# A change to a kernel

A Trainium2 kernel in raw Bass. Each change is traced through the code before it is run; then its result is given, and at the end why.

## The inputs

From the reference program:

~~~python
D_MODEL = 1024
BATCH = 1
SEQ = 512
DEPTH = 2
DEC_BATCH = 1
DEC_SEQ = 32
PAST_LEN = 1024
CHUNK = 64
N_A_LAYERS = DEPTH // 2
N_B_LAYERS = DEPTH - N_A_LAYERS
POOL_WINDOWS = (2, 4, 8, 16)
N_POOL_GROUPS = len(POOL_WINDOWS)
POOL_GROUP_DIM = D_MODEL // N_POOL_GROUPS
POOL_BUF = max(POOL_WINDOWS) - 1
N_HEADS = 16
HEAD_DIM = D_MODEL // N_HEADS
KV_WIDTH = N_HEADS * HEAD_DIM
ATTN_SCALE = HEAD_DIM ** -0.5
QBLOCK = 128
FORGET_BIAS = 2.0
N_EXPERTS = 16
N_EXPERT_GROUPS = 4
EXPERTS_PER_GROUP = N_EXPERTS // N_EXPERT_GROUPS
TOP_K = 2
D_EXPERT = D_MODEL // 2
EPS = 1e-6
NEG_INF = -1e30
kernel_name = 'yoco_pool_fox_moe_stream_step'
_drawn_inputs = setup_inputs
def setup_inputs(seed: int = 0) -> dict:
    key = jax.random.key(seed)
    ks = jax.random.split(key, 32)
    def nrm(k, shape, s):
        return s * jax.random.normal(k, shape, jnp.float32)
    return {
        'x_prompt': nrm(ks[0], (BATCH, SEQ, D_MODEL), 1.0),
        'x_sample': nrm(ks[1], (DEC_BATCH, DEC_SEQ, D_MODEL), 1.0),
        'cache_pool': nrm(ks[2], (N_A_LAYERS, DEC_BATCH, POOL_BUF, D_MODEL), 1.0),
        'cache_k': nrm(ks[3], (DEC_BATCH, PAST_LEN, N_HEADS, HEAD_DIM), 1.0),
        'cache_v': nrm(ks[4], (DEC_BATCH, PAST_LEN, N_HEADS, HEAD_DIM), 1.0),
        'cache_logf': jax.nn.log_sigmoid(FORGET_BIAS + nrm(ks[5], (DEC_BATCH, PAST_LEN, N_HEADS), 0.5)),
        'c_prompt': nrm(ks[6], (BATCH, D_MODEL), 1.0),
        'c_sample': nrm(ks[7], (DEC_BATCH, D_MODEL), 1.0),
        'ada_w': nrm(ks[8], (DEPTH, D_MODEL, 6 * D_MODEL), 0.5 * D_MODEL ** -0.5),
        'ada_b': nrm(ks[9], (DEPTH, 6 * D_MODEL), 0.02),
        'norm_g': 1.0 + nrm(ks[10], (DEPTH, 2, D_MODEL), 0.02),
        'w_pool': nrm(ks[11], (N_A_LAYERS, N_POOL_GROUPS, POOL_GROUP_DIM, POOL_GROUP_DIM), POOL_GROUP_DIM ** -0.5),
        'pool_scale': 1.0 + nrm(ks[12], (N_A_LAYERS, D_MODEL), 0.1),
        'kv_ada_w': nrm(ks[13], (D_MODEL, 2 * D_MODEL), 0.5 * D_MODEL ** -0.5),
        'kv_ada_b': nrm(ks[14], (2 * D_MODEL,), 0.02),
        'kv_norm': 1.0 + nrm(ks[15], (D_MODEL,), 0.02),
        'w_kvf': nrm(ks[16], (D_MODEL, 2 * KV_WIDTH + N_HEADS), D_MODEL ** -0.5),
        'b_f': FORGET_BIAS + nrm(ks[17], (N_HEADS,), 0.5),
        'k_norm': 1.0 + nrm(ks[18], (HEAD_DIM,), 0.02),
        'w_q': nrm(ks[19], (N_B_LAYERS, D_MODEL, KV_WIDTH), D_MODEL ** -0.5),
        'q_norm': 1.0 + nrm(ks[20], (N_B_LAYERS, HEAD_DIM), 0.02),
        'w_o': nrm(ks[21], (N_B_LAYERS, KV_WIDTH, D_MODEL), KV_WIDTH ** -0.5),
        'w_router': nrm(ks[22], (D_MODEL, N_EXPERTS), D_MODEL ** -0.5),
        'b_router': nrm(ks[23], (N_EXPERTS,), 0.01),
        'w_gate': nrm(ks[24], (DEPTH, N_EXPERTS, D_MODEL, D_EXPERT), D_MODEL ** -0.5),
        'w_up': nrm(ks[25], (DEPTH, N_EXPERTS, D_MODEL, D_EXPERT), D_MODEL ** -0.5),
        'w_down': nrm(ks[26], (DEPTH, N_EXPERTS, D_EXPERT, D_MODEL), D_EXPERT ** -0.5),
    }
def setup_inputs(seed=0):
    import zlib
    import numpy as np
    out = dict(_drawn_inputs(seed))
    spreads = {}
    factors = {'cache_logf': 8.0, 'k_norm': 2.834, 'q_norm': 8.0}
    for name, (base, spread) in spreads.items():
        noise = np.random.default_rng([zlib.crc32(name.encode()), seed]).standard_normal(out[name].shape)
        drawn = base * np.exp(spread * noise) if base else spread * noise
        out[name] = jnp.asarray(drawn.astype(out[name].dtype))
    for name, factor in factors.items():
        out[name] = (out[name] * factor).astype(out[name].dtype)
    return out
~~~

## The kernel

This version passes the check below. Parts that the changes do not touch are left out, as marked.

~~~python
import concourse.bass as bass
from concourse import mybir
from contextlib import ExitStack
def bass_yoco_stream_step(
    nc, x_prompt, x_sample, cache_pool, cache_k, cache_v, cache_logf, c_prompt, c_sample,
    ada_w, ada_b, norm_g, w_pool, pool_scale, kv_ada_w, kv_ada_b, kv_norm, w_kvf, b_f,
    k_norm, w_q, q_norm, w_o, w_router, b_router, w_gate, w_up, w_down,
    y_prompt, y_sample, pool_prompt, k_prompt, v_prompt, logf_prompt,
    pool_sample, k_sample, v_sample, logf_sample,
):
    fp32, bf16, i32 = mybir.dt.float32, mybir.dt.bfloat16, mybir.dt.int32
    ALU, ACT, AX = mybir.AluOpType, mybir.ActivationFunctionType, mybir.AxisListType
    P = 128
    D = x_prompt.shape[2]
    SEQ, DEC = x_prompt.shape[1], x_sample.shape[1]
    PAST = cache_k.shape[1]
    NH, HD = cache_k.shape[2], cache_k.shape[3]
    NE = w_router.shape[1]
# ... lines 19 to 25 left out
    KC = D // P
    KE = DE // P
    TP = SEQ // P
    TS = TP
    NT = TP + 1
    TOK = SEQ + DEC
    NPAIR = NH // 2
    CT = PAST // P
    NF = TP + CT + 1
# ... lines 35 to 37 left out
    NASSIGN = 2 * TOK
    NOV = NASSIGN // P
# ... lines 40 to 47 left out
    for grp in range(7):
        w, c0 = (ada_w[0], grp * 2048) if grp < 3 else (kv_ada_w, 0) if grp == 3 else (ada_w[1], (grp - 4) * 2048)
# ... lines 50 to 52 left out
    q_v = w_q[0].rearrange("(p k) n -> p k n", k=KC)
    o_v = w_o[0].rearrange("(p k) n -> p k n", k=KC)
    proj_src = ([kvf_v[:, :, 512 * c:512 * (c + 1)] for c in range(4)]
                + [q_v[:, :, 512 * c:512 * (c + 1)] for c in range(2)]
                + [o_v[:, :, 512 * c:512 * (c + 1)] for c in range(2)])
    wg_v = w_gate.rearrange("l e (p k) f -> (l e) p (k f)", k=KC)
    wu_v = w_up.rearrange("l e (p k) f -> (l e) p (k f)", k=KC)
    wd_v = w_down.rearrange("l e (p k) f -> (l e) p (k f)", k=KE)
    G_SLOT, U_SLOT, D_SLOT = 0, 2, 4
    NPE = NE // 2
    ada_slot = [n % 6 for n in range(NADA)]
    before0 = [ada_slot.count(s) for s in range(6)]
    before_proj = [n + NPE for n in before0]
    before1 = [n + (4 if s < 2 else 0) for s, n in enumerate(before_proj)]
    MOE_BEFORE = [before0, before1]
    ctx = ExitStack()
    with ctx:
        def sb(name, shape, dt=fp32):
            return ctx.enter_context(nc.sbuf_tensor(name, shape, dt))
        def sem(name):
            return ctx.enter_context(nc.semaphore(name))
        x = sb("x", [P, NT, D])
        h = sb("h", [P, NT, D])
        hT_raw = sb("hT_raw", [P, KC * TOK])
        ring = sb("ring", [P, 6, 4096])
# ... lines 78 to 85 left out
        hf = h[:, :, :].rearrange("p t d -> p (t d)")
# ... lines 87 to 92 left out
        rf = ring[:, :, :].rearrange("p s n -> p (s n)")
        kk = rf[:, 8192:8192 + NT * D].rearrange("p (t d) -> p t d", t=NT)
        qq = rf[:, 13312:13312 + NT * D].rearrange("p (t d) -> p t d", t=NT)
        vv = rf[:, 18432:18432 + NT * D].rearrange("p (t d) -> p t d", t=NT)
        yg = rf[:, 8192:8192 + NT * 2 * D].rearrange("p (t r n) -> p t r n", t=NT, r=2)
        kT = hT
        qT = hf[:, 0:KC * TOK].rearrange("p (k t) -> p k t", k=KC)
        nfb = rf[:, 8192:8192 + NH * SEQ].rearrange("p (h t k) -> p h t k", h=NH, t=TP)
        oo = rf[:, 0:NT * D].rearrange("p (t d) -> p t d", t=NT)
# ... lines 102 to 114 stand in the diff
        causal = sb("causal", [P, P], bf16)
        smask = sb("smask", [P, DEC])
        tri_s = sb("tri_s", [P, P])
        tri_i = sb("tri_i", [P, P])
        ones = sb("ones", [P, P])
        bands = sb("bands", [P, 3, NPG, P])
        wrf = sb("wrf", [P, KC, 2, NE])
        sel = sb("sel", [P, 2, NE])
        stage = sb("stage", [P, 2, 512])
        adab = sb("adab", [P, 2, 512])
# ... lines 125 to 147 left out
        t5 = sb("t5", [P, 8, NT])
# ... lines 149 to 164 left out
        fqs = sb("fqs", [P, 4])
        mx = sb("mx", [P, 8, 4])
        rs = sb("rs", [P, 8, 2])
        bandf = bands[:, :, :, :].rearrange("p a g n -> p (a g n)")
        Fs = bandf[:, 0:NF * NH].rearrange("p (t n) -> p t n", t=NF)
        tF = bandf[:, 256:256 + NF * NH].rearrange("p (t n) -> p t n", t=NF)
        fT = bandf[:, 512:768].rearrange("p (a n) -> p a n", a=2)
        z = bandf[:, 768:768 + NT * NH].rearrange("p (t n) -> p t n", t=NT)
        za = bandf[:, 896:896 + NT * NH].rearrange("p (t n) -> p t n", t=NT)
        ss = bandf[:, 1024:1024 + NT * NH].rearrange("p (t n) -> p t n", t=NT)
        qbs = stage[:, 1, 0:128].rearrange("p (a q) -> p a q", a=2)
        kns = stage[:, 1, 128:192].rearrange("p (a t) -> p a t", a=2)
        ind = adab[:, :, :].rearrange("p b n -> p (b n)")[:, 0:3 * NOV * NE].rearrange("p (a j e) -> p a j e", a=3, j=NOV)
        qbd = stage[:, 0, :].rearrange("p (j a q) -> p j a q", j=NPAIR, a=2)
        pb = [ctx.enter_context(nc.psum_tensor(f"pb{i}", [P, 512], fp32)) for i in range(8)]
        consts = sem("consts")
        bands_ready = sem("bands_ready")
        cachep_zero = sem("cachep_zero")
        cachep_loaded = sem("cachep_loaded")
        ident_ready = sem("ident_ready")
        slot_loaded = [sem(f"slot{i}_loaded") for i in range(6)]
# ... lines 186 to 192 left out
        bias_loaded = [sem(f"adab{i}_loaded") for i in range(2)]
        ada_staged = sem("ada_staged")
# ... lines 195 to 222 left out
        scattered = sem("scattered")
        xg_loaded = [sem(f"xg{i}_loaded") for i in range(2)]
        y_stored = [sem(f"y{i}_stored") for i in range(2)]
        yg_loaded = [sem(f"yg{i}_loaded") for i in range(NT)]
# ... lines 227 to 229 left out
        chain_v = sem("chain_v")
        chain_a = sem("chain_a")
        chain_p = sem("chain_p")
        proj_done = sem("proj_done")
        proj_act = sem("proj_act")
        proj_dve = sem("proj_dve")
        f_done = sem("f_done")
        part_done = sem("part_done")
        part_copied = sem("part_copied")
        f_abs = sem("f_abs")
        f_exp = sem("f_exp")
        f_1p = sem("f_1p")
        f_ln = sem("f_ln")
# ... lines 243 to 259 left out
        at_rinv = sem("at_rinv")
        at_t = sem("at_t")
        at_pt = sem("at_pt")
# ... lines 263 to 269 stand in the diff
        sa_s = sem("sa_s")
        sa_nb = sem("sa_nb")
        sa_exp = sem("sa_exp")
        sa_rinv = sem("sa_rinv")
        sa_t = sem("sa_t")
        sa_pt = sem("sa_pt")
# ... lines 276 to 282 stand in the diff
        o_done = sem("o_done")
        o_added = sem("o_added")
        class ExpertSems:
# ... lines 286 to 311 left out
        STAGES = [(0, 1, norm_g[0, 0]), (3, 4, norm_g[0, 1]), (6, 7, kv_norm), (8, 9, norm_g[1, 0]),
# ... lines 313 to 318 left out
        def _(sp):
            def load(slot, src):
                dst = ring[:, slot, :]
                if len(src.shape) == 3:
                    dst = dst.rearrange("p (k n) -> p k n", k=src.shape[1])
                sp.dma_start(dst, src).then_inc(slot_loaded[slot], 16)
            sp.dma_start(cs[:, 0, :], c_prompt[0].rearrange("(p k) -> p k", k=KC)).then_inc(c_loaded, 16)
            sp.dma_start(cs[:, 1, :], c_sample[0].rearrange("(p k) -> p k", k=KC)).then_inc(c_loaded, 16)
# ... lines 327 to 330 left out
            sp.dma_start(x[0:DEC, TS, :], x_sample[0]).then_inc(x_loaded, 16)
            for n in range(2, NADA):
                if n >= 6:
                    sp.wait_ge(unit_used, n - 5)
                if n >= 4:
                    sp.wait_ge(slot_loaded[ada_slot[n - 2]], 16 * ((n - 2) // 6 + 1))
                load(ada_slot[n], ada_src[n])
            def experts(layer):
                e0 = layer * NE
                def w(view, e):
                    return view[e0 + e] if isinstance(e, int) else \
                        view[bass.ds(e + e0, 1), :, :].rearrange("o p n -> p (o n)")
                def first(kind, e):
                    view, slot = {"g": (wg_v, G_SLOT + e), "u": (wu_v, U_SLOT + e), "d": (wd_v, D_SLOT + e)}[kind]
                    if layer == 0:
                        last = max(n for n in range(NADA) if ada_slot[n] == slot)
                        sp.wait_ge(unit_used, last + 1)
                    elif kind == "g":
                        sp.wait_ge(o_done, NT * (e + 1))
                    else:
                        sp.wait_ge(tr_done, 2 * NT * 6)
                    load(slot, w(view, e))
                def turn(e, par):
                    sp.wait_ge(E.gate, e + (e0 - 1))
                    load(G_SLOT + par, w(wg_v, e))
                    sp.wait_ge(E.down, 2 * e + (2 * e0 - 4))
                    load(D_SLOT + 1 - par, w(wd_v, e - 1))
# ... lines 358 to 364 stand in the diff
                first("d", 1)
                sp.wait_ge(E.up, e0 + 1)
                load(U_SLOT, w(wu_v, 2))
                turn(3, 1)
                with sp.Fori(2, NPE) as i:
# ... lines 370 to 372 left out
                load(D_SLOT + 1, w(wd_v, NE - 1))
                sp.wait_ge(pos_ready, layer + 1)
                n_ov = sp.value_load(tabi[0:1, NE + 2 * NOV:NE + 2 * NOV + 1], min_val=0, max_val=NOV)
                with sp.If(n_ov > 0):
                    sp.wait_ge(E.down, 2 * (e0 + NE))
                    with sp.Fori(0, n_ov) as j:
                        e = sp.value_load(tabi[0:1, bass.ds(j + NE, 1)], min_val=0, max_val=NE - 1)
                        for view, slot in ((wg_v, G_SLOT), (wu_v, U_SLOT), (wd_v, D_SLOT)):
                            sp.dma_start(ring[:, slot, :], w(view, e)).then_inc(ov_w[layer], 16)
                        sp.wait_ge(ov_y[layer], 16 * j + 16)
                        sp.sem_inc(passed_sp, 1)
            experts(0)
            for n in range(6):
# ... lines 386 to 389 left out
                load(n % 2, proj_src[n])
            sp.wait_ge(proj_act, 2 * NT)
            sp.wait_ge(proj_dve, 2 * NT)
            sp.dma_start(v_prompt[0].rearrange("(t p) h d -> p t (h d)", p=P), vv[:, 0:TP, :]).then_inc(kv_out, 16)
            sp.dma_start(v_sample[0].rearrange("p h d -> p (h d)"), vv[0:DEC, TS, :]).then_inc(kv_out, 16)
            sp.wait_ge(lf_ready, 1)
            sp.dma_start(logf_prompt[0].rearrange("(t p) h -> p t h", p=P), LF[:, 0:TP, :]).then_inc(kv_out, 16)
            sp.dma_start(logf_sample[0], LF[0:DEC, NF - 1, :]).then_inc(kv_out, 16)
            sp.wait_ge(qk_ready, NT)
            sp.dma_start(k_prompt[0].rearrange("(t p) h d -> p t (h d)", p=P), kk[:, 0:TP, :]).then_inc(kv_out, 16)
            sp.dma_start(k_sample[0].rearrange("p h d -> p (h d)"), kk[0:DEC, TS, :]).then_inc(kv_out, 16)
            sp.wait_ge(tr_done, 2 * NT * 6)
            for n in range(6, 8):
                load(n % 2, proj_src[n])
            experts(1)
            for t in range(NT):
                sp.wait_ge(combined, NT + t + 1)
                dst = y_prompt[0, t * P:(t + 1) * P, :] if t < TP else y_sample[0]
                sp.dma_start(dst, x[0:rows[t], t, :]).then_inc(out_stored, 16)
            sp.wait_ge(kv_out, 16 * 6)
# ... lines 410 to 412 left out
        def _(pool):
            g = nc.gpsimd
            count = [0]
            def link(ins):
                count[0] += 1
                ins.then_inc(chain_p, 1)
                pool.wait_ge(chain_p, count[0])
# ... lines 420 to 457 left out
            def load_ab(m):
                shift, scale, gain = STAGES[m]
# ... lines 460 to 488 left out
            def dispatch(layer):
# ... lines 490 to 496 left out
                def load_x(i, par, e):
                    off = pool.value_load(tabi[0:1, bass.ds(e, 1)] if not isinstance(e, int) else tabi[0:1, e:e + 1],
                                          min_val=0, max_val=NASSIGN)
                    g.dma_start(xg[:, par, :], xs_d[bass.ds(off, P), :]).then_inc(xg_loaded[par], 16)
                pool.wait_ge(scattered, 16 * 2 * NT * (layer + 1))
# ... lines 502 to 521 left out
                with pool.If(n_ov > 0):
                    with pool.Fori(0, n_ov) as j:
                        off = pool.value_load(tabi[0:1, bass.ds(NE + NOV + j, 1)], min_val=0, max_val=NASSIGN)
                        g.dma_start(xg[:, 0, :], xs_d[bass.ds(off, P), :]).then_inc(ov_x[layer], 16)
                        pool.wait_ge(ov_act[layer], 4 * j + 4)
                        pool.wait_ge(ov_dve[layer], 3 * j + 3)
                        g.dma_start(ys_d[bass.ds(j * P + NE * P, P), :], ysb[:, 0, :]).then_inc(ov_y[layer], 16)
                        pool.wait_ge(ov_y[layer], 16 * j + 16)
                for t in range(NT):
                    for r in range(2):
                        g.indirect_dma_start(
                            out=yg[0:rows[t], t, r, :], out_offset=None, in_=ys_d[:, :],
                            in_offset=bass.IndirectOffsetOnAxis(ap=posi[0:rows[t], 1, r, t:t + 1], axis=0),
# ... lines 535 to 538 left out
            pool.wait_ge(f_stored, 32)
            pool.wait_ge(tr_done, 2 * NT * 5)
            pool.wait_ge(kv_out, 16 * 6)
# ... lines 542 to 560 stand in the diff
            dispatch(1)
        @block.tensor
        def _(pe):
            T = nc.tensor
            def ada(grp, units=range(4)):
                bank = pb[grp % 2]
                if grp >= 2 and units[0] == 0:
                    pe.wait_ge(ada_staged, grp - 1)
                for u in units:
                    n = 4 * grp + u
                    pe.wait_ge(slot_loaded[ada_slot[n]], 16 * (n // 6 + 1))
# ... lines 572 to 801 left out
            T.transpose(pb[0][0:NF * NH - P, P:2 * P], ff[:, P:NF * NH], ident[:, :]).then_inc(fT_done, 1)
# ... lines 803 to 807 left out
            with pe.Fori(0, NPAIR) as j:
                def scores(n):
# ... lines 810 to 812 left out
                    bank = pb[n % 4]
# ... lines 814 to 830 left out
                def values(n):
                    s, b = divmod(n, TP)
                    pe.wait_ge(at_pt, NB * j + n + 1)
                    if n >= 2:
                        pe.wait_ge(at_o, NB * j + n - 1)
                    for c in range(b + 1):
                        last = T.matmul(pb[6 + n % 2][:, 0:HD], PT[:, n % 2, c * P:(c + 1) * P],
                                        vv[:, c, bass.ds(j * 2 * HD + s * HD, HD)], start=(c == 0), stop=(c == b))
# ... lines 839 to 841 left out
                for n in range(NB):
                    if n + 2 < NB:
                        scores(n + 2)
                    turn(n)
                    if n:
# ... lines 847 to 879 stand in the diff
            c = 0
            for u in range(2):
                pe.wait_ge(slot_loaded[u], 16 * (before_proj[u] + 4))
                w = ring[:, u, :]
                for t in range(NT):
                    if c >= 2:
                        pe.wait_ge(o_added, c - 1)
                    for k in range(KC):
                        last = T.matmul(pb[4 + c % 2][0:rows[t], :], hT[:, k, col[t]:col[t] + rows[t]],
                                        w[:, k * 512:(k + 1) * 512], start=(k == 0), stop=(k == KC - 1))
                    last.then_inc(o_done, 1)
# ... lines 891 to 895 left out
        def _(act):
            A = nc.scalar
            A.dma_start(wpool, w_pool[0].rearrange("g (k p) n -> p g k n", p=P)).then_inc(small_loaded, 16)
            A.dma_start(wrf[:, :, 0, :], w_router.rearrange("(p k) e -> p k e", k=KC)).then_inc(small_loaded, 16)
            A.dma_start(wrf[:, :, 1, :], kvf_v[:, :, 2 * D:2 * D + NH]).then_inc(small_loaded, 16)
            A.dma_start(brb[:, :], b_router.unsqueeze(0).to_broadcast([P, NE])).then_inc(small_loaded, 16)
            A.dma_start(bfb[:, :], b_f.unsqueeze(0).to_broadcast([P, NH])).then_inc(small_loaded, 16)
            A.dma_start(knb[:, :], k_norm.unsqueeze(0).to_broadcast([P, HD])).then_inc(small_loaded, 16)
            A.dma_start(qnb[:, :], q_norm[0:1, :].to_broadcast([P, HD])).then_inc(small_loaded, 16)
            act.wait_ge(cachep_zero, 1)
            A.dma_start(cachep[P - PBUF:P, :], cache_pool[0, 0]).then_inc(cachep_loaded, 16)
            def load_bias(grp):
                src = (ada_b[0], grp * 2048) if grp < 3 else (kv_ada_b, 0) if grp == 3 else (ada_b[1], (grp - 4) * 2048)
                if grp >= 2:
                    act.wait_ge(ada_staged, grp - 1)
                for s in range(2):
                    A.dma_start(adab[s:P:32, grp % 2, :],
                                src[0][src[1]:src[1] + 2048].rearrange("(j n) -> j n", j=4)).then_inc(bias_loaded[grp % 2], 16)
# ... lines 914 to 926 left out
            def square_all(m, ready):
                for t in range(NT):
                    ready(t)
                    A.activation(h[0:rows[t], t, :], x[0:rows[t], t, :], ACT.Square,
                                 accum_out=ssq[0:rows[t], t:t + 1]).then_inc(squares, 1)
# ... lines 932 to 975 left out
            def experts(layer):
# ... lines 977 to 1024 left out
                for t in range(NT):
                    act.wait_ge(yg_loaded[t], 32 * (layer + 1))
                    A.activation(yg[0:rows[t], t, 0, :], yg[0:rows[t], t, 0, :], ACT.Copy,
                                 scale=wts[0:rows[t], 0, t:t + 1]).then_inc(yg_scaled, 1)
# ... lines 1029 to 1034 left out
            def copy_proj(c, dst):
# ... lines 1036 to 1039 left out
                else:
                    for j in range(4):
                        c0 = 512 * (u % 2) + j * P
# ... lines 1043 to 1056 left out
            A.activation(za[:, :, :], za[:, :, :], ACT.Exp, scale=-1.0).then_inc(f_exp, 1)
# ... lines 1058 to 1067 left out
            A.activation(fT[:, 0, :], pb[0][:, 0:P], ACT.Copy, scale=-1.0).then_inc(fT_ready, 1)
            A.activation(fT[0:NF * NH - P, 1, :], pb[0][0:NF * NH - P, P:2 * P], ACT.Copy, scale=-1.0).then_inc(fT_ready, 1)
            act.wait_ge(fT_ready, 2)
            A.dma_start(f_d[0:P, :], fT[:, 0, :]).then_inc(f_stored, 16)
            A.dma_start(f_d[P:NF * NH, :], fT[0:NF * NH - P, 1, :]).then_inc(f_stored, 16)
# ... lines 1073 to 1078 left out
            with act.Fori(0, NPAIR) as j:
                for s in range(2):
                    A.activation(nfh[:, s, :], nfb[:, bass.ds(2 * j + s, 1), :, :].rearrange("p o t k -> p (o t k)"),
                                 ACT.Copy).then_inc(at_nf, 1)
                def expo(n):
                    w = (n % TP + 1) * P
                    act.wait_ge(at_nb, NB * j + n + 1)
                    A.activation(S_sb[:, n % 4, 0:w], S_sb[:, n % 4, 0:w], ACT.Exp, bias=mx[:, n, 2:3],
                                 accum_out=rs[:, n, 0:1]).then_inc(at_exp, 1)
                def out(n):
# ... lines 1089 to 1091 left out
                    A.activation(oo[:, b, bass.ds(j * 2 * HD + s * HD, HD)], pb[6 + n % 2][:, 0:HD], ACT.Copy,
                                 scale=rs[:, n, 1:2]).then_inc(at_o, 1)
                expo(0)
                expo(1)
                for n in range(NB):
                    if n + 2 < NB:
                        expo(n + 2)
# ... lines 1099 to 1119 stand in the diff
            experts(1)
        @block.vector
        def _(dve):
            V = nc.vector
            n_chain = [0]
            def link(ins):
                n_chain[0] += 1
                ins.then_inc(chain_v, 1)
                dve.wait_ge(chain_v, n_chain[0])
            link(V.memset(cT[:, :, :], 0.0))
            V.memset(adab[:, :, :], 0.0).then_inc(adab_zero, 1)
# ... lines 1131 to 1135 left out
            def stage_ada(grp):
# ... lines 1137 to 1140 left out
                V.tensor_tensor(stage[:, grp % 2, :], pb[grp % 2][:, :], adab[:, grp % 2, :], ALU.add).then_inc(ada_staged, 1)
# ... lines 1142 to 1144 left out
            for i, w in enumerate(WINDOWS):
# ... lines 1146 to 1149 left out
                ins = V.tensor_tensor(bands[:, 0, i, :], bands[:, 0, i, :], ident[:, :], ALU.subtract)
                if i + 1 < len(WINDOWS):
                    link(ins)
            ins.then_inc(bands_ready, 1)
            def norm(m, n_root, ready=None):
                if n_root:
                    dve.wait_ge(squares, NT * n_root)
                    V.tensor_scalar(ssq[:, :], ssq[:, :], 1.0 / D, EPS, ALU.mult, ALU.add).then_inc(ms_ready, 1)
# ... lines 1158 to 1162 left out
                V.scalar_tensor_tensor(out=mod[0:DEC, 0, 1, :], in0=mod[0:DEC, 0, 1, :], scalar=1.0,
                                       in1=gainb[0:DEC, :], op0=ALU.add, op1=ALU.mult).then_inc(a_ready, 1)
# ... lines 1165 to 1254 left out
            def places(layer):
# ... lines 1256 to 1283 left out
                jj = iotaj[one_row, :].unsqueeze(2).to_broadcast([1, NOV, NE])
# ... lines 1285 to 1301 left out
            def experts(layer):
# ... lines 1303 to 1308 left out
                def product(S, i, b):
# ... lines 1310 to 1313 left out
                    V.tensor_tensor(hact, pb[4][:, :], sg, ALU.mult).then_inc(S.hact, 1)
# ... lines 1315 to 1334 left out
                with dve.If(n_ov > 0):
                    with dve.Fori(0, n_ov) as j:
# ... lines 1337 to 1341 left out
                        V.tensor_tensor(hact, pb[4][:, :], sg, ALU.mult).then_inc(ov_dve[layer], 1)
# ... lines 1343 to 1345 left out
                for t in range(NT):
# ... lines 1347 to 1349 left out
                    link(V.scalar_tensor_tensor(out=y0, in0=y1, scalar=wts[0:r, 1, t:t + 1], in1=y0,
                                                op0=ALU.mult, op1=ALU.add))
                    link(V.tensor_tensor(y0, y0, mod[0:r, 2, s, :], ALU.mult))
# ... lines 1353 to 1360 stand in the diff
            norm(2, 3)
            copy_transposed(1, hT)
            def copy_proj(c):
                u, t = divmod(c, NT)
                dve.wait_ge(proj_done, c + 1)
                dst = (kk, vv, qq)[u // 2]
                if t < TP:
                    last = V.tensor_copy(dst[:, t, 512 * (u % 2):512 * (u % 2) + 512], pb[4 + c % 2][:, :])
                else:
                    for j in range(4):
                        c0 = 512 * (u % 2) + j * P
                        last = V.tensor_copy(dst[0:DEC, t, c0:c0 + P], pb[4 + c % 2][32 * j:32 * j + DEC, 0:P])
                last.then_inc(proj_dve, 1)
            def head_norm(src, gain, n0):
                for t in range(NT):
                    r = rows[t]
                    dve.wait_ge(qk_sq, n0 + t + 1)
                    V.tensor_reduce(ss[0:r, t, :], mod[0:r, 2, (n0 + t) % 2, :].rearrange("p (h d) -> p h d", h=NH),
                                    axis=AX.X, op=ALU.add).then_inc(qk_ss, 1)
                dve.wait_ge(qk_ss, n0 + NT)
                V.tensor_scalar(ss[:, :, :], ss[:, :, :], 1.0 / HD, EPS, ALU.mult, ALU.add).then_inc(qk_ms, 1)
                dve.wait_ge(qk_root, n0 // NT + 1)
                link(V.reciprocal(ss[:, :, :], ss[:, :, :]))
                for t in range(NT):
# ... lines 1385 to 1387 left out
                    V.tensor_tensor(v, v, bc(gain[0:r, :], NH, 1), ALU.mult).then_inc(qk_ready, 1)
# ... lines 1389 to 1396 left out
            V.scalar_tensor_tensor(out=za[:, :, :], in0=z[:, :, :], scalar=-1.0, in1=z[:, :, :],
                                   op0=ALU.mult, op1=ALU.max).then_inc(f_abs, 1)
# ... lines 1399 to 1435 left out
            with dve.Fori(0, NPAIR) as j:
                k = [0]
                def step_link(ins):
                    k[0] += 1
                    ins.then_inc(at_chain, 1)
                    dve.wait_ge(at_chain, K_AT * j + k[0])
                for s in range(2):
                    q = slice(64 * s, 64 * s + 64)
                    V.tensor_scalar(qz[q, s, :], qT[q, bass.ds(j, 1), 0:SEQ].rearrange("p o t -> p (o t)"),
                                    SCALE, None, ALU.mult).then_inc(at_q, 1)
                def add(n):
# ... lines 1447 to 1453 left out
                    dve.sem_inc(passed_dve, 1)
                    V.tensor_tensor_reduce(out=S_sb[:, n % 4, 0:w], in0=pb[n % 4][:, 0:w], in1=nfh[:, s, 0:w], scale=1.0,
                                           scalar=-3e38, op0=ALU.add, op1=ALU.max,
                                           accum_out=mx[:, n, 0:1]).then_inc(at_add, 1)
                    dve.wait_ge(at_add, NB * j + n + 1)
                    fq = Fs[:, b, bass.ds(j * 2 + s, 1)]
                    step_link(V.tensor_tensor(mx[:, n, 1:2], mx[:, n, 0:1], fq, ALU.add))
                    V.tensor_tensor(mx[:, n, 2:3], fq, mx[:, n, 1:2], ALU.subtract).then_inc(at_nb, 1)
                def rest(n):
                    w = (n % TP + 1) * P
                    dve.wait_ge(at_exp, NB * j + n + 1)
                    V.reciprocal(rs[:, n, 1:2], rs[:, n, 0:1]).then_inc(at_rinv, 1)
# ... lines 1466 to 1468 left out
                    V.tensor_copy(PT[:, n % 2, 0:w], pb[4 + n % 2][:, 0:w]).then_inc(at_pt, 1)
                add(0)
                add(1)
                for n in range(NB):
# ... lines 1473 to 1516 stand in the diff
                u, t = divmod(c, NT)
                dve.wait_ge(o_done, c + 1)
                add_half(pb[4 + c % 2], t, u, o_added)
            link(V.memset(t5[:, 0, :], 0.0))
            V.memset(t5[:, 1, :], 0.0).then_inc(g_free, 1)
            norm(4, 4)
            pick(1)
            places(1)
# ... lines 1525 to 1528 left out
def kernel(**inputs):
# ... lines 1530 to 1540 left out
    B, S, D = shape['x_prompt']
    BD, SD, _ = shape['x_sample']
    LA, _, PB, _ = shape['cache_pool']
    H, HD = shape['cache_k'][2:]
# ... lines 1545 to 1551 left out
~~~

## The check

Each version is built for the chip and then run in the instruction-level simulator with its race detector on. The run must end, and the outputs must be finite and agree with the reference within bounds. A version can fail by a data race, a semaphore race, a deadlock, NaN or inf, wrong values, a read of memory that it has not written, or a refusal by the build. The simulator fills memory that was never written with NaN and refuses most reads of bytes that still belong to an earlier tile. The race detector takes semaphore waits and drains, with what follows from them, as order. Queue order serves between TensorE's matmuls and transposes, except in the row-tile case below; on another engine it does not order a compute instruction's write after an earlier compute instruction's read, whatever the distance. It also counts as data races, when nothing orders them, two engines on one PSUM bank and 32-partition quadrant, reads included; two matmuls from different row tiles of one tiling mode into one bank and quadrant; and two Pool instructions in which different Q7 cores both read or both write the same 16 partitions, the cores being counted from each operand's start partition. A wait on an engine's compute instruction covers its earlier compute instructions. Most reads of SBUF or PSUM bytes last written under another tensor's name are refused, padding included.

## Change 1, to the kernel above

~~~diff
--- before.py
+++ after.py
@@ -102,13 +102,13 @@
         qz = rf[:, 5120:5120 + 2 * SEQ].rearrange("p (s t) -> p s t", s=2)
         S_sb = rf[:, 6144:8192].rearrange("p (b n) -> p b n", b=4)
         mf = mod[:, :, :, :].rearrange("p a s d -> p (a s d)")
-        PT = mf[:, 0:1024].rearrange("p (b n) -> p b n", b=2)
-        ck = mf[:, 0:2048].rearrange("p (t n) -> p t n", t=CT)
-        kTc = mf[:, 2048:4096].rearrange("p (a n) -> p a n", a=2)
-        cv = mf[:, 4096:6144].rearrange("p (t n) -> p t n", t=CT)
+        PT = rf[:, 23552:24576].rearrange("p (b n) -> p b n", b=2)
+        ck = [v.rearrange("p (t n) -> p t n", t=CT) for v in (mf[:, 0:2048], rf[:, 16384:18432])]
+        cv = [v.rearrange("p (t n) -> p t n", t=CT) for v in (mf[:, 2048:4096], rf[:, 8192:10240])]
+        bias_s = [mf[:, 4096:4096 + (CT + 1) * P], rf[:, 10240:10240 + (CT + 1) * P]]
+        kTc = rf[:, 11392:13440].rearrange("p (a n) -> p a n", a=2)
         SK = PAST + DEC
         Ss = rf[:, 6144:6144 + SK]
-        bias_s = hf[:, 0:NF * 0 + (CT + 1) * P]
         PTs = hf[:, 1152:1152 + (CT + 1) * P].rearrange("p (t n) -> p t n", t=CT + 1)
         ident = sb("ident", [P, P])
         identb = sb("identb", [P, P], bf16)
@@ -263,7 +263,7 @@
         at_pv = sem("at_pv")
         at_o = sem("at_o")
         at_chain = sem("at_chain")
-        sa_loaded = sem("sa_loaded")
+        sa_loaded = [sem(f"sa{i}_loaded") for i in range(2)]
         sa_q = sem("sa_q")
         sa_kt = sem("sa_kt")
         sa_kte = sem("sa_kte")
@@ -276,7 +276,6 @@
         sa_pv = sem("sa_pv")
         sa_o = sem("sa_o")
         sa_chain = sem("sa_chain")
-        sa_ready = sem("sa_ready")
         passed_sp = sem("passed_sp")
         passed_dve = sem("passed_dve")
         norm_mul = sem("norm_mul")
@@ -358,7 +357,9 @@
                     sp.wait_ge(E.up, e + (e0 - 1))
                     load(U_SLOT + par, w(wu_v, e))
                 order = ["g0", "u0", "g1", "d0", "u1"] if layer == 0 else ["u0", "d0", "u1", "g0", "g1"]
-                for kind, e in order:
+                for n, (kind, e) in enumerate(order):
+                    if layer == 0 and n == 2:
+                        sp.wait_ge(scattered, 16 * 2 * NT)
                     first(kind, int(e))
                 sp.wait_ge(E.gate, e0 + 1)
                 load(G_SLOT, w(wg_v, 2))
@@ -542,19 +543,22 @@
             for t in range(TP):
                 src = f_d[t * NH:(t + 1) * NH, :].unsqueeze(0).to_broadcast([P, NH, P])
                 g.dma_start(nfb[:, :, t, :], src).then_inc(nfb_loaded, 16)
-            pool.wait_ge(at_o, TP * NH)
             ckv = cache_k[0].rearrange("(t p) (g h) d -> g p t (h d)", p=P, g=4)
             cvv = cache_v[0].rearrange("(t p) (g h) d -> g p t (h d)", p=P, g=4)
             fv = f_d.rearrange("(i g j) k -> g j i k", g=4, j=4)
-            pool.wait_ge(sa_ready, 1)
-            with pool.Fori(0, 4) as gi:
-                g.dma_start(ck, ckv[bass.ds(gi, 1)].rearrange("o p t n -> p (o t) n")).then_inc(sa_loaded, 16)
-                g.dma_start(cv, cvv[bass.ds(gi, 1)].rearrange("o p t n -> p (o t) n")).then_inc(sa_loaded, 16)
+            for gi in range(4):
+                if gi == 1:
+                    pool.wait_ge(at_o, TP * NH)
+                if gi >= 2:
+                    pool.wait_ge(sa_o, 2 * gi - 2)
+                b = gi % 2
+                g.dma_start(ck[b], ckv[gi]).then_inc(sa_loaded[b], 16)
+                g.dma_start(cv[b], cvv[gi]).then_inc(sa_loaded[b], 16)
                 for j in range(4):
-                    src = fv[bass.ds(gi, 1), j, TP:NF, :]
-                    g.dma_start(bias_s[32 * j:32 * j + 32, :].rearrange("p (i k) -> p i k", i=CT + 1),
-                                src.to_broadcast([32, CT + 1, P])).then_inc(sa_loaded, 16)
-                pool.wait_ge(sa_o, 2 * gi + 2)
+                    src = fv[gi, j, TP:NF, :].unsqueeze(0)
+                    g.dma_start(bias_s[b][32 * j:32 * j + 32, :].rearrange("p (i k) -> p i k", i=CT + 1),
+                                src.to_broadcast([32, CT + 1, P])).then_inc(sa_loaded[b], 16)
+            pool.wait_ge(sa_o, 8)
             load_g(2)
             load_ab(4)
             load_g(3)
@@ -847,33 +851,35 @@
                         values(n - 1)
                 values(NB - 1)
                 pe.wait_ge(at_o, NB * j + NB)
-            with pe.Fori(0, 4) as gi:
-                pe.wait_ge(sa_loaded, 96 * gi + 96)
-                for a in range(2):
-                    for b in range(2):
-                        bank = pb[2 * a + b]
-                        for c in range(4):
-                            last = T.transpose(bank[:, c * P:(c + 1) * P], ck[:, 4 * b + c, a * P:(a + 1) * P], ident[:, :])
-                        last.then_inc(sa_kt, 1)
-                pe.wait_ge(sa_kte, 4 * gi + 4)
-                pe.wait_ge(sa_q, gi + 1)
-                for a in range(2):
-                    for b in range(2):
-                        T.matmul(pb[4 + b][64 * a:64 * a + 64, :], qbs[:, a, :], kTc[:, a, 512 * b:512 * b + 512],
-                                 start=True, stop=True)
-                    last = T.matmul(pb[6][64 * a:64 * a + 64, 0:DEC], qbs[:, a, :],
-                                    kns[:, a, :], start=True, stop=True)
-                last.then_inc(sa_s, 1)
-                pe.wait_ge(sa_exp, gi + 1)
-                for c in range(CT):
-                    last = T.transpose(pb[c // 4][:, (c % 4) * P:(c % 4 + 1) * P], Ss[:, c * P:(c + 1) * P], ident[:, :])
-                T.transpose(pb[2][0:DEC, 0:P], Ss[:, PAST:SK], ident[:, :]).then_inc(sa_t, 1)
-                pe.wait_ge(sa_pt, 3 * gi + 3)
-                for c in range(CT):
-                    T.matmul(pb[7][:, 0:4 * HD], PTs[:, c, :], cv[:, c, :], start=(c == 0), stop=False)
-                T.matmul(pb[7][:, 0:4 * HD], PTs[0:DEC, CT, :], vv[0:DEC, TS, bass.ds(gi * 4 * HD, 4 * HD)],
-                         start=False, stop=True).then_inc(sa_pv, 1)
-                pe.wait_ge(sa_o, 2 * gi + 2)
+            with pe.Fori(0, 2) as gp:
+                for par in range(2):
+                    gi = gp * 2 + par
+                    pe.wait_ge(sa_loaded[par], 96 * gp + 96)
+                    for a in range(2):
+                        for b in range(2):
+                            bank = pb[2 * a + b]
+                            for c in range(4):
+                                last = T.transpose(bank[:, c * P:(c + 1) * P], ck[par][:, 4 * b + c, a * P:(a + 1) * P], ident[:, :])
+                            last.then_inc(sa_kt, 1)
+                    pe.wait_ge(sa_kte, 4 * gi + 4)
+                    pe.wait_ge(sa_q, gi + 1)
+                    for a in range(2):
+                        for b in range(2):
+                            T.matmul(pb[4 + b][64 * a:64 * a + 64, :], qbs[:, a, :], kTc[:, a, 512 * b:512 * b + 512],
+                                     start=True, stop=True)
+                        last = T.matmul(pb[6][64 * a:64 * a + 64, 0:DEC], qbs[:, a, :],
+                                        kns[:, a, :], start=True, stop=True)
+                    last.then_inc(sa_s, 1)
+                    pe.wait_ge(sa_exp, gi + 1)
+                    for c in range(CT):
+                        last = T.transpose(pb[c // 4][:, (c % 4) * P:(c % 4 + 1) * P], Ss[:, c * P:(c + 1) * P], ident[:, :])
+                    T.transpose(pb[2][0:DEC, 0:P], Ss[:, PAST:SK], ident[:, :]).then_inc(sa_t, 1)
+                    pe.wait_ge(sa_pt, 3 * gi + 3)
+                    for c in range(CT):
+                        T.matmul(pb[7][:, 0:4 * HD], PTs[:, c, :], cv[par][:, c, :], start=(c == 0), stop=False)
+                    T.matmul(pb[7][:, 0:4 * HD], PTs[0:DEC, CT, :], vv[0:DEC, TS, bass.ds(gi * 4 * HD, 4 * HD)],
+                             start=False, stop=True).then_inc(sa_pv, 1)
+                    pe.wait_ge(sa_o, 2 * gi + 2)
             transposes(oo, 5, lambda t: None, by_stride)
             pe.wait_ge(tr_act, 6 * NT)
             pe.wait_ge(tr_dve, 6 * NT)
@@ -1099,21 +1105,23 @@
                     if n:
                         out(n - 1)
                 out(NB - 1)
-            with act.Fori(0, 4) as gi:
-                for b in range(2):
-                    act.wait_ge(sa_kt, 4 * gi + b + 1)
-                    A.activation(kTc[:, 0, 512 * b:512 * b + 512], pb[b][:, :], ACT.Copy).then_inc(sa_kte, 1)
-                act.wait_ge(sa_nb, gi + 1)
-                A.activation(Ss, Ss, ACT.Exp, bias=mx[:, 7, 2:3], accum_out=rs[:, 7, 0:1]).then_inc(sa_exp, 1)
-                act.wait_ge(sa_t, gi + 1)
-                A.activation(PTs[:, 0:4, :], pb[0][:, :].rearrange("p (c t) -> p c t", c=4), ACT.Copy).then_inc(sa_pt, 1)
-                act.wait_ge(sa_pv, gi + 1)
-                act.wait_ge(sa_rinv, gi + 1)
-                for jj in range(2):
-                    last = A.activation(oo[0:DEC, TS, bass.ds(gi * 4 * HD + jj * HD, HD)],
-                                        pb[7][32 * jj:32 * jj + 32, jj * HD:(jj + 1) * HD], ACT.Copy,
-                                        scale=rs[32 * jj:32 * jj + 32, 7, 1:2])
-                last.then_inc(sa_o, 1)
+            with act.Fori(0, 2) as gp:
+                for par in range(2):
+                    gi = gp * 2 + par
+                    for b in range(2):
+                        act.wait_ge(sa_kt, 4 * gi + b + 1)
+                        A.activation(kTc[:, 0, 512 * b:512 * b + 512], pb[b][:, :], ACT.Copy).then_inc(sa_kte, 1)
+                    act.wait_ge(sa_nb, gi + 1)
+                    A.activation(Ss, Ss, ACT.Exp, bias=mx[:, 7, 2:3], accum_out=rs[:, 7, 0:1]).then_inc(sa_exp, 1)
+                    act.wait_ge(sa_t, gi + 1)
+                    A.activation(PTs[:, 0:4, :], pb[0][:, :].rearrange("p (c t) -> p c t", c=4), ACT.Copy).then_inc(sa_pt, 1)
+                    act.wait_ge(sa_pv, gi + 1)
+                    act.wait_ge(sa_rinv, gi + 1)
+                    for jj in range(2):
+                        last = A.activation(oo[0:DEC, TS, bass.ds(gi * 4 * HD + jj * HD, HD)],
+                                            pb[7][32 * jj:32 * jj + 32, jj * HD:(jj + 1) * HD], ACT.Copy,
+                                            scale=rs[32 * jj:32 * jj + 32, 7, 1:2])
+                    last.then_inc(sa_o, 1)
             copy_transposed(5, hT)
             square_all(4, lambda t: act.wait_ge(o_added, NT + t + 1))
             route(1)
@@ -1353,8 +1361,8 @@
                     V.tensor_tensor(x[0:r, t, :], x[0:r, t, :], y0, ALU.add).then_inc(combined, 1)
             pick(0)
             stage_ada(5)
+            places(0)
             stage_ada(6)
-            places(0)
             experts(0)
             link(V.memset(t5[:, 0, :], 0.0))
             V.memset(t5[:, 1, :], 0.0).then_inc(g_free, 1)
@@ -1473,44 +1481,44 @@
                     if n + 2 < NB:
                         add(n + 2)
                     rest(n)
-            link(V.memset(t5[:, 0, :], 0.0))
-            V.memset(t5[:, 1, :], 0.0).then_inc(sa_ready, 1)
-            with dve.Fori(0, 4) as gi:
-                k = [0]
-                def link_s(ins):
-                    k[0] += 1
-                    ins.then_inc(sa_chain, 1)
-                    dve.wait_ge(sa_chain, 4 * gi + k[0])
-                V.tensor_copy(kns, kT[:, bass.ds(2 * gi, 2), SEQ:TOK])
-                V.tensor_copy(qbs, qbd[:, bass.ds(2 * gi, 2), :, :].rearrange("p j a b -> p j (a b)")).then_inc(sa_q, 1)
-                for b in range(2):
-                    dve.wait_ge(sa_kt, 4 * gi + 3 + b)
-                    V.tensor_copy(kTc[:, 1, 512 * b:512 * b + 512], pb[2 + b][:, :]).then_inc(sa_kte, 1)
-                dve.wait_ge(sa_loaded, 96 * gi + 96)
-                link_s(V.tensor_tensor(bias_s[:, PAST:SK], bias_s[:, PAST:SK], smask[:, :], ALU.add))
-                dve.wait_ge(sa_s, gi + 1)
-                dve.sem_inc(passed_dve, 1)
-                for b, (c0, c1) in enumerate(((0, 512), (512, PAST), (PAST, SK))):
-                    ins = V.tensor_tensor_reduce(out=Ss[:, c0:c1], in0=pb[4 + b][:, 0:c1 - c0], in1=bias_s[:, c0:c1],
-                                                 scale=1.0, scalar=-3e38, op0=ALU.add, op1=ALU.max,
-                                                 accum_out=mx[:, b, 0:1])
-                link_s(ins)
-                link_s(V.tensor_reduce(mx[:, 7, 0:1], mx[:, 0:3, 0], axis=AX.X, op=ALU.max))
-                fq = fqs[:, bass.ds(gi, 1)]
-                link_s(V.tensor_tensor(mx[:, 7, 1:2], mx[:, 7, 0:1], fq, ALU.add))
-                V.tensor_tensor(mx[:, 7, 2:3], fq, mx[:, 7, 1:2], ALU.subtract).then_inc(sa_nb, 1)
-                dve.wait_ge(sa_exp, gi + 1)
-                V.reciprocal(rs[:, 7, 1:2], rs[:, 7, 0:1]).then_inc(sa_rinv, 1)
-                dve.wait_ge(sa_t, gi + 1)
-                V.tensor_copy(PTs[:, 4:8, :], pb[1][:, :].rearrange("p (c t) -> p c t", c=4)).then_inc(sa_pt, 1)
-                V.tensor_copy(PTs[0:DEC, CT, :], pb[2][0:DEC, 0:P]).then_inc(sa_pt, 1)
-                dve.wait_ge(sa_pv, gi + 1)
-                dve.wait_ge(sa_rinv, gi + 1)
-                for jj in range(2, 4):
-                    last = V.tensor_scalar(oo[0:DEC, TS, bass.ds(gi * 4 * HD + jj * HD, HD)],
-                                           pb[7][32 * jj:32 * jj + 32, jj * HD:(jj + 1) * HD],
-                                           rs[32 * jj:32 * jj + 32, 7, 1:2], None, ALU.mult)
-                last.then_inc(sa_o, 1)
+            with dve.Fori(0, 2) as gp:
+                for par in range(2):
+                    gi = gp * 2 + par
+                    k = [0]
+                    def link_s(ins):
+                        k[0] += 1
+                        ins.then_inc(sa_chain, 1)
+                        dve.wait_ge(sa_chain, 4 * gi + k[0])
+                    V.tensor_copy(kns, kT[:, bass.ds(2 * gi, 2), SEQ:TOK])
+                    V.tensor_copy(qbs, qbd[:, bass.ds(2 * gi, 2), :, :].rearrange("p j a b -> p j (a b)")).then_inc(sa_q, 1)
+                    for b in range(2):
+                        dve.wait_ge(sa_kt, 4 * gi + 3 + b)
+                        V.tensor_copy(kTc[:, 1, 512 * b:512 * b + 512], pb[2 + b][:, :]).then_inc(sa_kte, 1)
+                    dve.wait_ge(sa_loaded[par], 96 * gp + 96)
+                    link_s(V.tensor_tensor(bias_s[par][:, PAST:SK], bias_s[par][:, PAST:SK], smask[:, :], ALU.add))
+                    dve.wait_ge(sa_s, gi + 1)
+                    dve.sem_inc(passed_dve, 1)
+                    for b, (c0, c1) in enumerate(((0, 512), (512, PAST), (PAST, SK))):
+                        ins = V.tensor_tensor_reduce(out=Ss[:, c0:c1], in0=pb[4 + b][:, 0:c1 - c0], in1=bias_s[par][:, c0:c1],
+                                                     scale=1.0, scalar=-3e38, op0=ALU.add, op1=ALU.max,
+                                                     accum_out=mx[:, b, 0:1])
+                    link_s(ins)
+                    link_s(V.tensor_reduce(mx[:, 7, 0:1], mx[:, 0:3, 0], axis=AX.X, op=ALU.max))
+                    fq = fqs[:, bass.ds(gi, 1)]
+                    link_s(V.tensor_tensor(mx[:, 7, 1:2], mx[:, 7, 0:1], fq, ALU.add))
+                    V.tensor_tensor(mx[:, 7, 2:3], fq, mx[:, 7, 1:2], ALU.subtract).then_inc(sa_nb, 1)
+                    dve.wait_ge(sa_exp, gi + 1)
+                    V.reciprocal(rs[:, 7, 1:2], rs[:, 7, 0:1]).then_inc(sa_rinv, 1)
+                    dve.wait_ge(sa_t, gi + 1)
+                    V.tensor_copy(PTs[:, 4:8, :], pb[1][:, :].rearrange("p (c t) -> p c t", c=4)).then_inc(sa_pt, 1)
+                    V.tensor_copy(PTs[0:DEC, CT, :], pb[2][0:DEC, 0:P]).then_inc(sa_pt, 1)
+                    dve.wait_ge(sa_pv, gi + 1)
+                    dve.wait_ge(sa_rinv, gi + 1)
+                    for jj in range(2, 4):
+                        last = V.tensor_scalar(oo[0:DEC, TS, bass.ds(gi * 4 * HD + jj * HD, HD)],
+                                               pb[7][32 * jj:32 * jj + 32, jj * HD:(jj + 1) * HD],
+                                               rs[32 * jj:32 * jj + 32, 7, 1:2], None, ALU.mult)
+                    last.then_inc(sa_o, 1)
             copy_transposed(5, hT)
             dve.wait_ge(g_loaded, 112)
             for c in range(2 * NT):
~~~

### Trace

1. Hunks in order.
 - Layout: `PT` moves from `mf` to `rf[23552:24576]`. `ck`, `cv` and `bias_s` become pairs, one half in `mod` and one in `ring`. `kTc` moves to `rf[11392:13440]`. `bias_s` leaves `hf`.
 - Semaphores: `sa_loaded` becomes two; `sa_ready` goes.
 - SP: in layer 0, `wait_ge(scattered, 16 * 2 * NT)` stands before `first("g", 1)`.
 - Pool: an unrolled loop over `gi` with group 0 prefetched, and waits on `at_o` and `sa_o`.
 - PE, ACT and DVE sample loops: `Fori(0, 2)` with `par` unrolled, buffers picked by `par`.
 - DVE, layer 0: `places(0)` now runs before `stage_ada(6)`.
 - DVE: the two memsets signalling `sa_ready` go.

2. `PT`. D = 1024, NT = 5, so `vv` is `rf[18432:23552]` and `PT` takes the 1024 columns after it, the tail of slot 5. The latest earlier users are the layer-0 down weights. Projection loads use slots 0 and 1 only. DVE's first `PT` copy comes after layer 0's combine, hence after PE's expert reads. Layer 1 refills slot 5 through `first("d", 1)`, which waits `tr_done >= 2 * NT * 6`. Those transposes follow the `PT` readers on PE. Closed.

3. Ring halves. `cv[1]` is 8192:10240, `bias_s[1]` 10240:11392 (9 * 128 = 1152), `kTc` 11392:13440, `ck[1]` 16384:18432. They are disjoint from each other and from `vv`. `nfb` covers 8192:16384. Does anything still read `nfb` when they are written? The group-1 DMAs follow `pool.wait_ge(at_o, TP * NH)` = 64. ACT's last `at_o` comes after its last `nfh` copy out of `nfb`, and a wait on an engine's compute instruction covers its earlier compute instructions. `kTc` is written after `sa_kt`, which PE gives only after `at_o` 64. `ck[1]` lies over tiles 3 and 4 of `qq`; Pool waited `tr_done >= 2 * NT * 5`. Closed by those waits.

4. Prefetch of group 0 into `mod`: `ck[0]` 0:2048, `cv[0]` 2048:4096, `bias_s[0]` 4096:5248. It is issued before `at_o`, while attention runs. `PT` no longer lies there. The squares in `mod[:, 2, ...]` are consumed by `head_norm` before `qk_ready`, and the `tr_done` and `f_stored` waits precede the loads. Whether the unprinted part of the attention setup uses `mod` cannot be told from these lines; the printed ones do not.

5. Counts. Each group issues 2 + 4 = 6 DMAs, 96 increments. `sa_loaded[0]` gets 96 for group 0 and 192 after group 2; `sa_loaded[1]` likewise for 1 and 3. The waits `96 * gp + 96` give 96 and 192. Can group 2's DMAs fill group 0's count? Group 2 waits `sa_o >= 2`, after both ACT and DVE finish group 0, which both needed its full load. Group 3 waits 4. Final `sa_o` is 8, and `wait_ge(sa_o, 8)` guards the later loads into `mod`. `fv[gi, j, TP:NF, :]` is [9, 128], unsqueezed to [1, 9, 128] and broadcast to 32. The shapes agree.

6. Removal of `sa_ready`. It guarded Pool's overwriting of old `PT` and of the `qT` region through old `bias_s`. In the sample loads neither `PT`, now in `ring`, nor the `qT` region is overwritten by a Pool DMA. `PTs` still overlays `qT`, but it is written after `sa_t`, and PE waited `sa_q`, which DVE gives after its last `qz` read. Closed.

7. The SP gate. Does it deadlock? All ada loads are issued before `experts(0)`. `first("g", 0)` needs unit 24 and `first("u", 0)` unit 26, both of group 6. PE's `ada(6)` waits `ada_staged >= 5`, reached by `stage_ada(4)`, before the moved lines. The scatters need `places(0)`, which now comes earlier on DVE and not later. No printed cycle; the PE order between group 6 and the placement matmuls is left out.

8. The move of `places(0)`. What do `places` and `stage_ada(6)` share? `ind = adab[:, :, :].rearrange("p b n -> p (b n)")[:, 0:3 * NOV * NE]...`. NASSIGN = 2 * 544 = 1088, NOV = 8, NE = 16, so `ind` is columns 0 to 383 of `adab`, the first 384 of half 0. `stage_ada(6)` adds `adab[:, grp % 2, :]`, and 6 % 2 = 0: the same half.

9. Is `ind` written inside `places`, on rows that matter? Its body is mostly left out, but it builds `jj` as `[1, NOV, NE]` on `one_row`, exactly one layer of `ind`'s shape, and `tabi`, the resulting table, is read at `[0:1]`, so the row is partition 0. `load_bias(6)` writes `adab[s:P:32, 0, :]` for s = 0, 1, which includes partition 0 and all 512 columns. The bytes overlap.

10. Is there order between that bias DMA and the `ind` writes? `load_bias(6)` is held only by `ada_staged >= 5`, and its completion goes to `bias_loaded[0]`. `stage_ada(5)`, now the last staging before `places(0)`, concerns half 1. The group-6 completion on `bias_loaded[0]` has its consumer in `stage_ada(6)`, formerly ahead of `places(0)` and now behind it. ACT work that DVE awaits shows at most that the DMA was issued; the Trainium skill's DMA page says only the full completion count of the semaphore tells that the data has landed. So DVE's writes and reads of `ind` on partition 0 and the bias DMA's writes are unordered.

11. If the DMA lands first in time, `ind` overwrites 384 bias values of partition 0, the prompt row, chunk j = 0, columns 4096 onward of `ada_b[1]`, and `stage_ada(6)` adds placement numbers in their place. If it lands later, the placement table can be spoiled. Either way the values are also bad, but the unordered pair is met earlier, during layer 0.

12. Weighing. The attention double-buffering holds on the printed lines; its riskiest access, the early write of `mod`, is closed by `tr_done`. The moved `places(0)` clobbers the half of `adab` that still carries group 6's bias, with no wait on that DMA between. The forecast is a data race reported on `adab`; wrong values in layer 1's modulation come second, should an unseen wait order the pair.

Verdict before the run: it fails with a data race (chance of passing: 8 in 100).

### Result

The version failed with a data race.

~~~text
RaceCondition: Single-core race (core 0)
WRITE(adab) without proper synchronization with prior op WRITE(adab) that updates adab0_loaded to 112, but this WRITE only waited on adab0_loaded >= 96. The prior op is SDMA packets on HWDGE queue of Activation (qActDynamicHW) engines 0,1,2,3 (#33 on engine 0).
Prior Instruction I-3801 : ACT DMACopy wait:S[ada_staged]>=5 out=[dt.float32@adab_set:[[32768, 4], [1, 512]]] in=[dt.float32@in_ada_b_dram_set+10240:[[512, 4], [1, 512]]] queue=qActDynamicHW mode=Copy oob_is_err=True cce_op=AluOpType.bypass single_packet=False ant_dge_precooked=False  update:S[adab0_loaded]+=16
Current Instruction I-4829 : DVE TensorTensor wait:S[chain_v]>=113 out=[dt.float32@adab_set:[[1024, 1], [1, 128]]] in=[dt.float32@iotaj_set:[[8, 1], [1, 8], [0, 16]], dt.float32@ovs_set:[[16, 1], [0, 8], [1, 16]]] op=AluOpType.subtract  update:S[chain_v]++1
~~~

## Trying a fix

Steps 8 to 10 found this: I-3801, group 6's first bias DMA, takes adab0_loaded from 96 to 112, and I-4829 is the DVE write of `ind`. Staging group 6 before `places(0)` supplies its wait and consumes the bias; a bare wait would leave it overwritten.

~~~diff
--- before.py
+++ after.py
@@ -1362,6 +1362,6 @@
             pick(0)
             stage_ada(5)
+            stage_ada(6)
             places(0)
-            stage_ada(6)
             experts(0)
             link(V.memset(t5[:, 0, :], 0.0))
~~~

`stage_ada(6)` again reads half 0 of `adab` before `ind` replaces it, as in the passing kernel. The kept SP gate on `scattered` closes no cycle: all ada loads are issued before `experts(0)`, so group 6 can be staged without `g1`. The main remaining risk is a later fault that the early stop hid, in the double-buffered sample loop or the early prefetch into `mod`; the printed waits cover both. Chance of passing: 86 in 100.

The patched version passed the check.

The passing run confirms that staging group 6 before `places(0)` removes the race and exposes no further fault; it was not run on a chip. It orders the two uses of half 0 and gives up the early placement, while the SP gate and double-buffering stay. "Supplies its wait" rests on left-out lines of `stage_ada`, and "the printed waits cover both" goes too far, since attention setup is partly unprinted. `ind` in half 1 of `adab`, consumed by `stage_ada(5)`, is an untested alternative.

## Why change 1 failed

Unless the DMA is made to wait for the scratch use, a scratch view may write the bytes that a DMA fills only after that DMA has landed and the data still needed there has been consumed. The DMA page of the Trainium skill gives the first half: only the full semaphore count shows that the data has landed. Before the change, running `stage_ada(6)` first protected `ind` on both counts. A chip would be exposed too: either the table or the bias could be spoiled.

The trace in hindsight. The forecast was right. Steps 8 to 10 decided it, and the message confirms them. Step 9 inferred the `ind` write from left-out lines of `places`, and step 10 the order inside `stage_ada(6)`; the message settles the write and the missing wait. Step 6 slips in "its last `qz` read": on the printed lines DVE reads `qT` and writes `qz`; its conclusion does not change. Steps 4 and 7, and "is closed by `tr_done`" in step 12, rest on left-out attention and PE lines; the first run stopped too early to test them, and the patched version passed with the early loads into `mod` and the SP gate still in it. Step 11 goes too far in "Either way the values are also bad": a DMA that lands after the last use of `ind` and before `stage_ada(6)` reads the bias spoils neither. Both of its harms come from the move of `places(0)` ahead of `stage_ada(6)` and go with the repair.

To carry over. When a block is moved ahead of another on one engine, list the scratch views it writes and check whether their bytes belong to a buffer with a DMA still in flight, or with data not yet read, whose completion wait or read stood in the block it overtook.
